# A change to a kernel

A Trainium2 kernel in Tile. Each change is traced through the code before it is run; then its result is given, and at the end why.

## The inputs

From the reference program:

~~~python
D_MODEL = 1024
BATCH = 1
SEQ = 1024
DEPTH = 1
GRID_W = 64
CTX_LEN = 256
MLSTM_HEADS = 4
MLSTM_DH = 128
MLSTM_W = MLSTM_HEADS * MLSTM_DH
MLSTM_CHUNK = 64
QK_CONV = 3
N_GATES = 4 * MLSTM_HEADS
ATTN_HEADS = 8
KV_HEADS = 2
ATTN_DH = 64
ATTN_W = ATTN_HEADS * ATTN_DH
KV_W = KV_HEADS * ATTN_DH
GQA_GROUP = ATTN_HEADS // KV_HEADS
WINDOW = 128
ATTN_BLOCK = 128
ROPE_BASE = 10000.0
ROPE_AXIS_PAIRS = ATTN_DH // 4
MIX_W = MLSTM_W + ATTN_W
IN_SPLITS = (2 * MLSTM_W, 3 * MLSTM_W, 4 * MLSTM_W, 4 * MLSTM_W + N_GATES,
             4 * MLSTM_W + N_GATES + ATTN_W, 4 * MLSTM_W + N_GATES + ATTN_W + KV_W)
IN_COLS = 4 * MLSTM_W + N_GATES + ATTN_W + 2 * KV_W
D_FF = 2816
FFN_CONV = 3
EPS = 1e-6
kernel_name = 'hymba_mlstm_swa_convglu_dit'
_drawn_inputs = setup_inputs
def setup_inputs(seed: int = 0) -> dict:
    key = jax.random.key(seed)
    ks = jax.random.split(key, 20)
    nrm = lambda k, shape, s: jax.random.normal(k, shape, jnp.float32) * s
    f_bias = jnp.linspace(3.0, 6.0, MLSTM_HEADS, dtype=jnp.float32)
    zero_h = jnp.zeros((MLSTM_HEADS,), jnp.float32)
    gate_base = jnp.stack([zero_h, f_bias, zero_h, f_bias]).reshape(-1)
    return {
        'x': nrm(ks[0], (BATCH, SEQ, D_MODEL), 1.0),
        'c': nrm(ks[1], (BATCH, D_MODEL), 1.0),
        'ctx': nrm(ks[2], (BATCH, CTX_LEN, D_MODEL), 1.0),
        'c_ctx': nrm(ks[3], (D_MODEL,), 1.0),
        'w_ada': nrm(ks[4], (DEPTH, D_MODEL, 6 * D_MODEL), 0.5 * D_MODEL ** -0.5),
        'b_ada': nrm(ks[5], (DEPTH, 6 * D_MODEL), 0.02),
        'norm_mix': 1.0 + nrm(ks[6], (DEPTH, D_MODEL), 0.02),
        'norm_ffn': 1.0 + nrm(ks[7], (DEPTH, D_MODEL), 0.02),
        'w_in': nrm(ks[8], (DEPTH, D_MODEL, IN_COLS), D_MODEL ** -0.5),
        'gate_b': gate_base[None, :] + nrm(ks[9], (DEPTH, N_GATES), 0.1),
        'qk_conv_w': nrm(ks[10], (DEPTH, QK_CONV, 2 * MLSTM_W), QK_CONV ** -0.5),
        'qk_conv_b': nrm(ks[11], (DEPTH, 2 * MLSTM_W), 0.02),
        'mlstm_norm': 1.0 + nrm(ks[12], (DEPTH, MLSTM_W), 0.02),
        'attn_sink': nrm(ks[13], (DEPTH, ATTN_HEADS), 0.5),
        'w_out': nrm(ks[14], (DEPTH, MIX_W, D_MODEL), MIX_W ** -0.5),
        'w_up': nrm(ks[15], (DEPTH, D_MODEL, 2 * D_FF), D_MODEL ** -0.5),
        'ffn_conv_w': nrm(ks[16], (DEPTH, FFN_CONV, D_FF), FFN_CONV ** -0.5),
        'ffn_conv_b': nrm(ks[17], (DEPTH, D_FF), 0.02),
        'w_down': nrm(ks[18], (DEPTH, D_FF, D_MODEL), D_FF ** -0.5),
        'final_norm': 1.0 + nrm(ks[19], (D_MODEL,), 0.02),
    }
def setup_inputs(seed=0):
    import zlib
    import numpy as np
    out = dict(_drawn_inputs(seed))
    spreads = {}
    factors = {'ctx': 3.172,
     'norm_mix': 8.0,
     'norm_ffn': 8.0,
     'qk_conv_b': 173.944,
     'mlstm_norm': 32.398,
     'attn_sink': 8.0,
     'ffn_conv_b': 23.414,
     'final_norm': 22.655}
    for name, (base, spread) in spreads.items():
        noise = np.random.default_rng([zlib.crc32(name.encode()), seed]).standard_normal(out[name].shape)
        drawn = base * np.exp(spread * noise) if base else spread * noise
        out[name] = jnp.asarray(drawn.astype(out[name].dtype))
    for name, factor in factors.items():
        out[name] = (out[name] * factor).astype(out[name].dtype)
    return out
~~~

## The kernel

This version passes the check below. Parts that the changes do not touch are left out, as marked.

~~~python
from contextlib import ExitStack
import numpy as np
import concourse.bass as bass
import concourse.tile as tile
from concourse import mybir
F32 = mybir.dt.float32
F32R = mybir.dt.float32r
BF16 = mybir.dt.bfloat16
AF = mybir.ActivationFunctionType
ALU = mybir.AluOpType
AX = mybir.AxisListType
PSUM = bass.MemoryType.PSUM
DRAM = bass.MemoryType.DRAM
P = 128
D = 1024
KT = D // P
SEQ = 1024
CTX = 256
NL = SEQ // P
NC = CTX // P
NCH = NL + NC
H = 4
DH = 128
AH = 8
KVH = 2
ADH = 64
FF = 2816
NF = FF // P
EPS = 1e-6
BIG = 1e30
XW = 272
PB = 6
RATE = 1.4
RATE3 = 0.37
QB = 2
GC = (-1, 1, 3, 5)
NA = 1
LAG = 2
LW3 = 12
FN = 7
TN = 5
SA = 2
LW = 5
WBS = (4, 4, 5, 6)
HB = 2
CUT = 4
MV = ((1, 3), (3,), (1, 3))
SP = {}
# ... lines 49 to 53 left out
NSP = _o
RW = {}
# ... lines 56 to 59 left out
NRW = _o
def build(tc, I, out, dbg=None):
    nc = tc.nc
    dbg = dbg or {}
    V, S, G, T = nc.vector, nc.scalar, nc.gpsimd, nc.tensor
    top = ExitStack()
    cp = top.enter_context(tc.tile_pool(name="cp", bufs=1))
    ident = cp.tile([P, P], F32, name="ident")
    identr = cp.tile([P, P], F32R, name="identr")
    identb = cp.tile([P, P], BF16, name="identb")
    ones = cp.tile([P, P], F32, name="ones")
    amask = cp.tile([P, 2, P], BF16, name="amask")
    nsink = cp.tile([P, AH], F32, name="nsink")
    sp = cp.tile([P, NSP], F32, name="sp")
    ada2 = cp.tile([P, 32], F32, name="ada2")
    scc = cp.tile([P, KT], F32, name="scc")
    eps_t = cp.tile([P, 1], F32, name="eps_t")
    cp.tile([P, 24], F32, name="pad")
    def spc(n, i=0, w=1):
        a = SP[n][0] + i
        return sp[:, a:a + w]
    def rwc(n, i=0, w=None):
        a, b = RW[n]
        return rw[:, a + i:(b if w is None else a + i + w)]
    nc.sync.dma_start(sp[:], I["sp"])
    nc.sync.dma_start(ident[:], I["cst"][:, 0])
    def dump(name, ap):
        if name in dbg:
            nc.sync.dma_start(dbg[name], ap)
    kvp = top.enter_context(tc.tile_pool(name="kvp", bufs=1, space=DRAM))
    kv_d = kvp.tile([NCH, P, 2 * P], F32, name="kv_d")
    q_d = kvp.tile([NL, P, AH, P], F32, name="q_d")
    row_d = kvp.tile([32, P], F32, name="row_d")
    x2_d = [kvp.tile([P, D], F32, name=f"x2_d{b}") for b in range(NL)]
    act_d = [kvp.tile([P, SEQ], F32, name=f"act_d{m}") for m in range(NF)]
    rstk = ExitStack()
    rp = rstk.enter_context(tc.tile_pool(name="rp", bufs=1, side="right"))
    ym = rp.tile([P, NL, 512], F32, name="ym")
    p1 = ExitStack()
    hps = [p1.enter_context(tc.tile_pool(name=f"hp{n}", bufs=1)) for n in range(2)]
    hl = [[hps[n].tile([P, KT, 512], F32R, name=f"hl{n}{i}") for i in range(2)] for n in range(2)]
    cstk = ExitStack()
    sr = cstk.enter_context(tc.tile_pool(name="sr", bufs=2, side="right"))
    hcp = cstk.enter_context(tc.tile_pool(name="hcp", bufs=1, side="right"))
    hc = [hcp.tile([P, KT, CTX], F32R, name=f"hc{i}") for i in range(2)]
    def hsl(part, kt, c):
        if c < NC:
            return hc[part][:, kt, c * P:(c + 1) * P]
        c -= NC
        return hl[c // 4][part][:, kt, c % 4 * P:(c % 4 + 1) * P]
    st = p1.enter_context(tc.tile_pool(name="st", bufs=2))
    def load_split(src, w, rawf=None):
        hi, lo = (st.tile([P, KT, XW], F32R, name=n, tag=n)[:].rearrange("p a b -> p (a b)")[:, :KT * w]
                  .rearrange("p (k f) -> p k f", k=KT) for n in ("wh", "wl"))
        for q in range(2):
            ks = slice(4 * q, 4 * q + 4)
            raw = rawf() if rawf else sr.tile([P, 4, XW], F32, name="wr", tag="wr")
            nc.sync.dma_start(raw[:, :, :w], src[:, ks, :])
            S.copy(hi[:, ks, :w], raw[:, :, :w])
            V.tensor_tensor(out=lo[:, ks, :w], in0=raw[:, :, :w], in1=hi[:, ks, :w].bitcast(F32), op=ALU.subtract)
        return hi, lo
    pdk, pkk, plk, pa_ = (ExitStack() for _ in range(4))
    pd = pdk.enter_context(tc.tile_pool(name="pd", bufs=2, space=PSUM, side="right"))
    pk = pkk.enter_context(tc.tile_pool(name="pk", bufs=1, space=PSUM))
    pl = plk.enter_context(tc.tile_pool(name="pl", bufs=4, space=PSUM))
    xp = p1.enter_context(tc.tile_pool(name="xp", bufs=2))
    gates = xp.tile([P, NCH, 16], F32, name="gates", bufs=1)
    tri = xp.tile([P, 2, P], F32, name="tri", bufs=1)
    bigr = xp.tile([P, 2, P], F32R, name="bigr", bufs=1)
    rw = xp.tile([P, 536], F32, name="rw", bufs=1)
    rope = xp.tile([P, 2, NL, ADH], F32, name="rope", bufs=1)
    p0 = ExitStack()
    xt = p0.enter_context(tc.tile_pool(name="xt", bufs=1))
    xin = p0.enter_context(tc.tile_pool(name="xin", bufs=3))
    xT = xt.tile([P, KT, NCH * P], F32, name="xT")
    ssum = xt.tile([P, NCH], F32, name="ssum")
    rstd = xt.tile([P, NCH], F32, name="rstd")
    sc = xt.tile([P, 2 * KT], F32, name="sc")
    arow = xt.tile([2, 2048], F32, name="arow")
    modG = xt.tile([P, KT, 2], F32, name="modG")
    modS = xt.tile([P, KT, 2], F32, name="modS")
    V.memset(eps_t[:], EPS)
    V.memset(ones[:], 1.0)
    V.tensor_scalar(out=spc("qkc", 0, 32), in0=spc("qkc", 0, 32), scalar1=0.5, scalar2=None, op0=ALU.mult)
    S.activation(sc[:], spc("c", 0, 2 * KT), AF.Silu)
    V.tensor_copy(scc[:], sc[:].rearrange("p (k j) -> p k j", j=2)[:, :, 0])
    def x_tile(c):
        xi = xin.tile([P, D], F32, name="xi", tag="xi")
        src = I["ctx"][c * P:(c + 1) * P, :] if c < NC else I["x"][(c - NC) * P:(c - NC + 1) * P, :]
        nc.sync.dma_start(xi[:], src)
        jk = xin.tile([P, D], BF16, name="jk", tag="jk", bufs=1)
# ... lines 151 to 153 left out
        V.tensor_scalar(out=xi[:], in0=xi[:], scalar1=rstd[:, c:c + 1], scalar2=None, op0=ALU.mult)
        for q in range(2):
            pt = pl.tile([P, 4, P], F32, name="pt", tag="l")
# ... lines 157 to 160 left out
    def bc(ap, n):
        return ap.unsqueeze(2).broadcast_to([ap.shape[0], ap.shape[1], n])
    pas = {}
    def ada_piece(n, q, cut=1):
        if q == 0:
            pas[n] = pd.tile([P, 512], F32, name="pa", tag="d")
        pa = pas[n][:2]
        wt = st.tile([P, KT, XW], F32R, name="wt", tag=("wh", "wl")[q])
# ... lines 169 to 179 left out
    def scalars(half):
        pmt = pl.tile([P, 512], F32, name="pm", tag="l")
        pm = pmt[:, 0:16].rearrange("p (i j c) -> p i j c", i=2, j=4)
        for i in range(2):
            for j in range(4):
                o_ = 1024 * i + 512 * half + j * P
                T.transpose(pm[:, i, j, :], arow[:, o_:o_ + P], ident[:2, :2])
        k4 = slice(4 * half, 4 * half + 4)
        V.tensor_tensor(out=modS[:, k4], in0=pm[:, 0], in1=bc(spc("bsh_a", 4 * half, 4), 2), op=ALU.add)
        V.tensor_tensor(out=modG[:, k4], in0=pm[:, 1], in1=bc(spc("bsc_a", 4 * half, 4), 2), op=ALU.add)
        V.scalar_tensor_tensor(out=modG[:, k4], in0=modG[:, k4], scalar=1.0, in1=bc(spc("nmix", 4 * half, 4), 2),
                               op0=ALU.add, op1=ALU.mult)
    def modulate(half, grp):
        t0, w, j, dst = ((0, 256, 1, hc), (256, 512, 0, hl[0]), (768, 512, 0, hl[1]))[grp]
        for kt in range(4 * half, 4 * half + 4):
            hh = xin.tile([P, 512], F32, name="hh", tag="hh", bufs=HB)
            eng = V if kt % 4 in MV[grp] else G
            eng.tensor_scalar(out=hh[:, :w], in0=xT[:, kt, t0:t0 + w], scalar1=modG[:, kt, j:j + 1],
                              scalar2=modS[:, kt, j:j + 1], op0=ALU.mult, op1=ALU.add)
            S.copy(dst[0][:, kt, 0:w], hh[:, :w])
            V.tensor_tensor(out=dst[1][:, kt, 0:w], in0=hh[:, :w],
                            in1=dst[0][:, kt, 0:w].bitcast(F32), op=ALU.subtract)
# ... lines 202 to 219 left out
    bigf = xin.tile([P, D], F32, name="bigf", tag="xi")[:].rearrange("p (a b c) -> p a b c", a=4, b=2)
# ... lines 221 to 224 left out
    V.tensor_scalar(out=rwc("gain"), in0=rwc("gain"), scalar1=0.5, scalar2=None, op0=ALU.mult)
# ... lines 226 to 229 left out
    V.tensor_scalar(out=nsink[:], in0=rwc("sink"), scalar1=-1.0, scalar2=None, op0=ALU.mult)
    p0.close()
    mstk = ExitStack()
    gp = mstk.enter_context(tc.tile_pool(name="gp", bufs=1))
    qk = mstk.enter_context(tc.tile_pool(name="qk", bufs=2))
    tp = mstk.enter_context(tc.tile_pool(name="tp", bufs=2))
    astk = ExitStack()
    ap2 = astk.enter_context(tc.tile_pool(name="ap2", bufs=2))
    def mm3(ps, st_hi, st_lo, mv_hi, mv_lo, first, last):
        T.matmul(ps, st_hi, mv_hi, start=first, stop=False)
        T.matmul(ps, st_hi, mv_lo, start=False, stop=False)
        T.matmul(ps, st_lo, mv_hi, start=False, stop=last)
    for c in range(NCH):
        px = pd.tile([P, 512], F32, name="px", tag="d")
        for kt in range(KT):
            mm3(px[:, :XW], hsl(0, kt, c), hsl(1, kt, c), wX[0][:, kt, :], wX[1][:, kt, :], kt == 0, kt == KT - 1)
        V.tensor_tensor(out=gates[:, c, :], in0=px[:, 0:16], in1=rwc("gate_b"), op=ALU.add)
        kv = xp.tile([P, 2 * P], F32, name="kv", tag="kv", bufs=3)
        if c < NC:
            S.copy(kv[:], px[:, 16:XW])
        else:
            S.copy(kv[:, P:], px[:, 16 + P:XW])
            kr = xp.tile([P, P], F32, name="kr", tag="kr")
            S.copy(kr[:], px[:, 16:16 + P])
            ta = xp.tile([P, 2, P], F32, name="ta", tag="ta", bufs=1)
# ... lines 255 to 263 left out
    def g80(name, dt=F32):
        return gp.tile([P, 2, NCH, H], dt, name=name)
# ... lines 266 to 269 left out
    rr = gp.tile([40, 2, P], F32, name="rr")
    cm = gp.tile([40, 2, P], F32, name="cm")
    dg = gp.tile([40, 2, 40], F32, name="dg")
# ... lines 273 to 275 left out
    M_ = lf
# ... lines 277 to 279 left out
    def gate_chain():
# ... lines 281 to 283 left out
        V.scalar_tensor_tensor(out=fl(e_), in0=fl(z), scalar=-1.0, in1=fl(z), op0=ALU.mult, op1=ALU.min)
        S.activation(fl(e_), fl(e_), AF.Exp)
        V.tensor_scalar(out=fl(u_), in0=fl(e_), scalar1=2.0, scalar2=None, op0=ALU.add)
        V.reciprocal(fl(u_), fl(u_))
        V.tensor_tensor(out=fl(e_), in0=fl(e_), in1=fl(u_), op=ALU.mult)
        V.tensor_tensor(out=fl(u_), in0=fl(e_), in1=fl(e_), op=ALU.mult)
        V.tensor_scalar(out=fl(pz), in0=fl(u_), scalar1=1.0 / 15, scalar2=None, op0=ALU.mult)
        for k in (13, 11, 9, 7, 5, 3):
            V.scalar_tensor_tensor(out=fl(pz), in0=fl(pz), scalar=1.0 / k, in1=fl(u_), op0=ALU.add, op1=ALU.mult)
        V.scalar_tensor_tensor(out=fl(pz), in0=fl(pz), scalar=1.0, in1=fl(e_), op0=ALU.add, op1=ALU.mult)
        V.tensor_scalar(out=fl(z), in0=fl(z), scalar1=0.0, scalar2=None, op0=ALU.min)
        V.scalar_tensor_tensor(out=fl(lf), in0=fl(pz), scalar=-2.0, in1=fl(z), op0=ALU.mult, op1=ALU.add)
        yield
        pg = pl.tile([P, 512], F32, name="pg", tag="l")
# ... lines 298 to 302 left out
        V.tensor_tensor(out=fl(a_), in0=fl(li), in1=fl(cum), op=ALU.subtract)
        yield
        pr = pl.tile([P, 512], F32, name="pr", tag="l")
# ... lines 306 to 310 left out
        V.tensor_scalar(out=dg[:, 0], in0=ident[:40, :40], scalar1=cm[:, 0, P - 1:P], scalar2=None, op0=ALU.mult)
        V.tensor_scalar(out=dg[:, 1], in0=ident[:40, :40], scalar1=cm[:, 1, 0:1], scalar2=None, op0=ALU.mult)
        yield
        pc = pl.tile([P, 512], F32, name="pc", tag="l")
# ... lines 315 to 325 left out
        V.tensor_tensor(out=fl(M_), in0=fl(m0), in1=fl(cmx), op=ALU.max)
        V.tensor_copy(fl(mh), fl(M_))
        V.tensor_tensor(out=fl(ml), in0=fl(M_), in1=fl(mh).bitcast(F32), op=ALU.subtract)
        V.tensor_tensor(out=fl(gi), in0=fl(m0), in1=fl(M_), op=ALU.subtract)
        S.activation(fl(gi), fl(gi), AF.Exp)
        V.scalar_tensor_tensor(out=fl(gfl), in0=fl(cum), scalar=-1.0, in1=fl(M_), op0=ALU.mult, op1=ALU.subtract)
        V.tensor_scalar(out=fl(gfl), in0=fl(gfl), scalar1=88.0, scalar2=None, op0=ALU.min)
        S.activation(fl(gfl), fl(gfl), AF.Exp)
        V.tensor_tensor(out=fl(gw), in0=fl(a_), in1=fl(me), op=ALU.subtract)
        S.activation(fl(gw), fl(gw), AF.Exp)
        V.tensor_scalar(out=fl(gw), in0=fl(gw), scalar1=float(DH) ** -0.5, scalar2=None, op0=ALU.mult)
        V.tensor_tensor(out=fl(gd), in0=fl(m0), in1=fl(me), op=ALU.subtract)
        S.activation(fl(gd), fl(gd), AF.Exp)
        yield
    def conv(dst, ps, w, cb):
        S.activation(dst, ps[:, :w], AF.Identity, bias=spc("qkc", cb + 3), scale=spc("qkc", cb + 1))
        V.scalar_tensor_tensor(out=dst[:, 1:w], in0=ps[:, 0:w - 1], scalar=spc("qkc", cb), in1=dst[:, 1:w],
                               op0=ALU.mult, op1=ALU.add)
        V.scalar_tensor_tensor(out=dst[:, 0:w - 1], in0=ps[:, 1:w], scalar=spc("qkc", cb + 2), in1=dst[:, 0:w - 1],
                               op0=ALU.mult, op1=ALU.add)
    def silu(dst, ps, w):
        S.activation(ps[:, :w], dst, AF.Tanh)
        V.scalar_tensor_tensor(out=dst, in0=ps[:, :w], scalar=1.0, in1=dst, op0=ALU.add, op1=ALU.mult)
    marks = []
    def heads():
        return (qk.tile([P, NCH * P], F32, name="kT", tag="kT"), qk.tile([P, SEQ], F32, name="qT", tag="qT"),
                qk.tile([P, NCH, DH + 1], F32, name="va", tag="va"))
    def dense(h, wkq, wvo, kT, qT, va):
        def kq(which):
            pp = pk.tile([P, SEQ], F32, name="pp", tag="pp")
            pc_ = pd.tile([P, 512], F32, name="pc_", tag="d") if which == 0 else None
# ... lines 357 to 378 left out
        def vo(b):
            pv = pd.tile([P, 512], F32, name="pv", tag="d")
            for kt in range(KT):
                mm3(pv[:, :256], hsl(0, kt, NC + b), hsl(1, kt, NC + b), wvo[0][0][:, kt, :256], wvo[0][1][:, kt, :256],
                    kt == 0, kt == KT - 1)
                if kt % 2:
                    yield 0.64
            S.copy(va[:, NC + b, 0:DH], pv[:, 0:DH])
            marks.append(V.tensor_copy(ym[:, b, h * DH:(h + 1) * DH], pv[:, DH:2 * DH]).ins)
            while later:
                silu(*later.pop())
# ... lines 390 to 393 left out
        pc_ = pd.tile([P, 512], F32, name="pc_", tag="d")
# ... lines 395 to 399 left out
        vct = xp.tile([P, CTX], F32, name="vct", tag="kv", bufs=3)
# ... lines 401 to 404 left out
        pt = pl.tile([P, 512], F32, name="pt", tag="l")
# ... lines 406 to 417 left out
    def mlstm(h, kT, qT, va):
        cbk = tp.tile([P, NL, DH + 1], F32, name="cbk", tag="cbk", bufs=1)
        kwf = tp.tile([P, NCH - 1, DH], F32, name="kwf", tag="kwf", bufs=1)
        hid = tp.tile([P, NL, DH], F32, name="hid", tag="hid", bufs=1)
        hss = tp.tile([P, NL], F32, name="hss", tag="hss")
# ... lines 423 to 426 left out
        def tr(c):
            pn = pl.tile([P, 512], F32, name="pn", tag="l")
            T.transpose(pn[:, 0:P], kT[:, c * P:(c + 1) * P], ident[:])
            kwb = None
            if c != NC:
                kwb = tp.tile([P, DH], F32, name="kwb", tag="kwb", bufs=3)
                kins[0] = S.activation(kwb[:], pn[:, 0:P], AF.Copy, scale=g1(gw, 1, c)).ins
            if c < NCH - 1:
                V.tensor_scalar(out=kwf[:, c], in0=pn[:, 0:P], scalar1=g1(gw, 0, c), scalar2=None, op0=ALU.mult)
            return pn, kwb
# ... lines 437 to 441 left out
        for i, c in enumerate(order[1][:-1]):
# ... lines 443 to 448 left out
            if c == 1:
                nx = tp.tile([P, E1], F32, name="cst", tag="cst")[:]
# ... lines 451 to 471 left out
        def step(c, ps):
            T.matmul(ps, kwf[:, c], va[:, c], start=True, stop=True)
            nx = tp.tile([P, E1], F32, name="cst", tag="cst")
            if cf[0] is None:
                V.tensor_copy(nx[:], ps)
            else:
                V.scalar_tensor_tensor(out=nx[:], in0=cf[0], scalar=g1(gd, 0, c), in1=ps, op0=ALU.mult, op1=ALU.add)
            cf[0] = nx[:]
        def first(c):
            b = c - NC
            dm = tp.tile([P, 4, P], F32R, name="dm", tag="dm")
# ... lines 483 to 485 left out
            pe = pl.tile([P, 512], F32, name="pe", tag="l")
# ... lines 487 to 491 left out
            ee = tp.tile([P, 2, P], F32, name="ee", tag="ee")
# ... lines 493 to 497 left out
        def second(c, ee):
            b = c - NC
            qs = qT[:, b * P:(b + 1) * P]
            pj = pl.tile([P, 512], F32, name="pj", tag="l")
            pi = pl.tile([P, 512], F32, name="pi", tag="l")
# ... lines 503 to 508 left out
            nm = tp.tile([P, 2, E1], F32, name="nm", tag="nm")
# ... lines 510 to 512 left out
            dn = tp.tile([P, 2], F32, name="dn", tag="dn")
# ... lines 514 to 520 left out
        for c in range(NC):
            pn = pl.tile([P, 512], F32, name="pn", tag="l")
# ... lines 523 to 532 left out
        def finish():
            S.activation(hss[:], hss[:], AF.Sqrt, bias=eps_t[:], scale=1.0 / DH)
            V.reciprocal(hss[:], hss[:])
            for b in range(NL):
                V.scalar_tensor_tensor(out=yv[:, b], in0=hid[:, b], scalar=hss[:, b:b + 1], in1=yv[:, b],
                                       op0=ALU.mult, op1=ALU.mult)
# ... lines 539 to 542 left out
    onesr = gp.tile([P, P], F32R, name="onesr")
    V.tensor_copy(onesr[:], ones[:])
    def ada_second(n):
        acc = ap2.tile([P, 512], F32, name="acc", tag="acc")
        for kt in range(KT):
            w2 = ap2.tile([P, 512], F32, name="w2", tag="w2")
# ... lines 549 to 555 left out
        pq = pl.tile([P, 512], F32, name="pq", tag="l")
        for j in range(4):
            T.matmul(pq[:, j:j + 1], acc[:, j * P:(j + 1) * P], ones[:, 0:1], start=True, stop=True)
        V.tensor_tensor(out=ada2[:, 4 * n:4 * n + 4], in0=pq[:, 0:4], in1=spc("b2", 4 * n, 4), op=ALU.add)
        yield
    def ada_next():
        if ada_todo:
            g = ada_second(ada_todo.pop(0))
            next(g)
            if ada_prev:
                next(ada_prev.pop())
            ada_prev.append(g)
        elif ada_prev:
            next(ada_prev.pop())
    def row(i):
        return row_d[8 * i:8 * i + 8, :].rearrange("(o a) b -> o (a b)", o=1).broadcast_to([P, D])
    def kprep(c):
        kb = xp.tile([P, KVH, 2, ADH], F32, name="kb", tag="kv", bufs=3)
        for i in range(2):
            nc.sync.dma_start(kb[:, :, i], kv_d[c][:, 0:P].rearrange("p (g e) -> p g e", g=KVH))
        yield
        pt = pO.tile([P, 512], F32, name="po", tag="o") if c % 2 else pU.tile([P, 2 * P], F32, name="u", tag="u")
        for g in range(KVH):
            T.transpose(pt[:, g * P:(g + 1) * P], kb[:, g].rearrange("p a e -> p (a e)"), ident[:])
        pv = pt[:, 0:256].rearrange("p (g s) -> p g s", g=KVH)
        hi, lo = (kT2[i][:, :, c * P:(c + 1) * P] for i in range(2))
        S.copy(hi, pv)
        V.tensor_tensor(out=lo, in0=pv, in1=hi.bitcast(F32), op=ALU.subtract)
    def qproj(i, b):
        px = pd.tile([P, 512], F32, name="px", tag="d")
# ... lines 586 to 590 left out
        if i == 0:
            zs.append(pq.tile([P, 2, 2 * P], F32, name="z", tag="p_", bufs=PB, padded_shape=[P, 2, 320]))
        qt = zs[b][:, i]
        S.activation(qt, px[:, :256], AF.Copy, scale=float(ADH) ** -0.5)
        ta = xp.tile([P, 2 * P], F32, name="ta3", tag="ta", bufs=1)
        q4 = qt.rearrange("p (h e) -> p h e", h=4)
        rp_ = lambda j: rope[:, j, b].unsqueeze(1).broadcast_to([P, 4, ADH])
        G.tensor_tensor(out=ta[:].rearrange("p (h e) -> p h e", h=4), in0=q4, in1=rp_(1), op=ALU.mult)
        V.tensor_tensor(out=q4, in0=q4, in1=rp_(0), op=ALU.mult)
        tv = ta[:].rearrange("p (a s j) -> p a s j", s=2, j=16)
        qv = qt.rearrange("p (a s j) -> p a s j", s=2, j=16)
        G.tensor_tensor(out=qv[:, :, 0], in0=qv[:, :, 0], in1=tv[:, :, 1], op=ALU.subtract)
        G.tensor_tensor(out=qv[:, :, 1], in0=qv[:, :, 1], in1=tv[:, :, 0], op=ALU.add)
    def qtrans(i, b):
        qs = pq.tile([P, 4, 2, ADH], F32R, name="qs", tag="qs", bufs=3)
        qh = zs[b][:, i].rearrange("p (h e) -> p h e", h=4)
        S.copy(qs[:, :, 0], qh)
        V.tensor_tensor(out=qs[:, :, 1], in0=qh, in1=qs[:, :, 0].bitcast(F32), op=ALU.subtract)
        yield
        pt = pl.tile([P, 512], F32, name="pt", tag="l")
        for j in range(4):
            T.transpose(pt[:, j * P:(j + 1) * P].bitcast(F32R), qs[:, j].rearrange("p a e -> p (a e)"), identr[:])
        QT = pq.tile([P, 4, P], F32R, name="QTo", tag="QTo", bufs=2)
        S.copy(QT[:], pt[:].rearrange("p (j q) -> p j q", j=4))
        nc.sync.dma_start(q_d[b][:, 4 * i:4 * i + 4, :], QT[:].bitcast(F32))
    def load_wo(kt, eng, pool, tag=None):
        raw = wm.tile([P, D], F32, name="wor", tag="wor", bufs=2)
        nc.sync.dma_start(raw[:], I["w_out"][kt * P:(kt + 1) * P, :])
        eng.tensor_tensor(out=raw[:], in0=raw[:], in1=rga[:], op=ALU.mult)
        hi, lo = (w4(F32R, "wo4") if tag else pool.tile([P, D], F32R, name=f"wo{n}{kt}") for n in "hl")
        S.copy(hi[:], raw[:])
        V.tensor_tensor(out=lo[:], in0=raw[:], in1=hi[:].bitcast(F32), op=ALU.subtract)
        return hi, lo
    def load_vv(k):
        raw = wm.tile([P, D], F32, name="wor", tag="wor", bufs=2)
        rv = raw[:, 0:5 * P].rearrange("p (c e) -> p c e", c=5)
        nc.sync.dma_start(rv, kv_d[5 * k:5 * k + 5, :, P:].rearrange("c p e -> p c e"))
        rv = rv.rearrange("p c (g e) -> p c g e", g=KVH)
        vh, vl = (vv[:, 5 * k:5 * k + 5, :, j * ADH:(j + 1) * ADH] for j in range(2))
        S.copy(vh, rv)
        V.tensor_tensor(out=vl, in0=rv, in1=vh.bitcast(F32), op=ALU.subtract)
    QTs = {}
    def load_q(b):
        QTs[b] = wm.tile([P, AH, P], F32R, name="QT", tag="QT", bufs=2)
        return nc.sync.dma_start(QTs[b][:].bitcast(F32), q_d[b]).ins
    zs, wos, kgens, loads = [], [], [], []
    qpend = []
    def push(g):
        next(g)
        qpend.append(g)
        if len(qpend) > LAG:
            next(qpend.pop(0), 0)
    qseq = [(i, b) for h_ in range(2) for i in range(2) for b in range(4 * h_, 4 * h_ + 4)]
    def qgen():
        for t, (i, b) in enumerate(qseq):
            yield from qproj(i, b)
            if t:
                push(qtrans(*qseq[t - 1]))
            for _ in range(-(-len(kgens) // max(2 * NL - 1 - t, 1))):
                push(kgens.pop(0))
            if loads:
                loads.pop(0)()
            if t == 2 * NL - 2:
                load_q(0)
# ... lines 655 to 670 left out
    for h in range(H):
# ... lines 672 to 674 left out
        else:
            wq = [load_split(I["w_q"][0], 256)]
            late = lambda: wq.append(load_split(I["w_q"][1], 256, lambda: pq.tile([P, 4, 256], F32, name="wr", tag="rga")))
# ... lines 678 to 680 left out
            prw = pl.tile([P, 512], F32, name="prw", tag="l")
            T.transpose(prw[:32, 0:P], ada2[:], ident[:])
            arw = ap2.tile([P, 512], F32, name="arw", tag="w2")
# ... lines 684 to 687 left out
            pq = rstk.enter_context(tc.tile_pool(name="pq", bufs=1, side="right"))
# ... lines 689 to 692 left out
        with tc.manual_schedule(engines={mybir.EngineType.PE}):
            rate = RATE if nh else RATE3
            for n, _ in enumerate(mlstm(h, *cur)):
                if n == (LW if nh else LW3):
                    late()
                    if h == H - 1:
                        rga = pq.tile([P, D], F32, name="rga", tag="rga")
# ... lines 700 to 709 left out
            if nh is None:
                mstk.close()
                plk.close()
                pl = pT = pa_.enter_context(tc.tile_pool(name="pT", bufs=2, space=PSUM))
                pO = pa_.enter_context(tc.tile_pool(name="pO", bufs=1, space=PSUM))
                pU = pa_.enter_context(tc.tile_pool(name="pU", bufs=1, space=PSUM))
                wm = rstk.enter_context(tc.tile_pool(name="wm", bufs=1, side="right"))
                kT2 = [wm.tile([P, KVH, NCH * P], F32R, name=f"kT2{i}") for i in range(2)]
                vv = wm.tile([P, NCH, KVH, P], F32R, name="vv")
# ... lines 719 to 729 left out
    yp = p2.enter_context(tc.tile_pool(name="yp", bufs=1))
    yTa = yp.tile([P, 4, SEQ], F32, name="yTa")
    wop = p2.enter_context(tc.tile_pool(name="wop", bufs=1))
    pb_ = ExitStack()
    t3 = pb_.enter_context(tc.tile_pool(name="t3", bufs=2, reuse_waits="tile"))
    xs = {}
    lastk = ExitStack()
    lw = lastk.enter_context(tc.tile_pool(name="lw", bufs=6))
    w4 = lambda dt, n: lw.tile([P, D], dt, name=n, tag="w4")
    x2t = lambda: lw.tile([P, D], F32, name="x2", tag="x2", bufs=2)
    t2 = pa_.enter_context(tc.tile_pool(name="t2", bufs=2))
    def wout_m(b):
        pt = pT.tile([P, 512], F32, name="pt", tag="l")
# ... lines 743 to 745 left out
        ph = t2.tile([P, 512], F32R, name="ymh", tag="ymh", bufs=1)
        pl_ = t2.tile([P, 512], F32R, name="yml", tag="yml", bufs=1)
        S.copy(ph[:], pt[:])
        yield
        V.tensor_tensor(out=pl_[:], in0=pt[:], in1=ph[:].bitcast(F32), op=ALU.subtract)
# ... lines 751 to 753 left out
        for n in range(2):
            ns = slice(512 * n, 512 * n + 512)
            po = pO.tile([P, 512], F32, name="po", tag="o")
# ... lines 757 to 764 left out
    def wout_f(b):
        bs = slice(b * P, (b + 1) * P)
        yh = t2.tile([P, 4, P], F32R, name="yh", tag="ymh", bufs=1)
        yl = t2.tile([P, 4, P], F32R, name="yl", tag="yml", bufs=1)
        xb = t3.tile([P, D], F32, name="x2", tag="x2")
# ... lines 770 to 773 left out
        V.tensor_tensor(out=yl[:], in0=yTa[:, :, bs], in1=yh[:].bitcast(F32), op=ALU.subtract)
        yield
        for n in range(2):
            ns = slice(512 * n, 512 * n + 512)
            po = pO.tile([P, 512], F32, name="po", tag="o")
# ... lines 779 to 785 left out
    class Pair:
        def __init__(self, b, g, r):
            self.b, self.g, self.r = b, g, r
            self.lb, self.hb = max(b - 1, 0), min(b + 1, NL - 1)
            self.nb = self.hb - self.lb + 1
            self.nk = CTX + self.nb * P
            self.nkb = 2 + self.nb
            self.h0 = 4 * g + 2 * r
            self.nm, self.ss = (t2.tile([P, 2], F32, name=n, tag=n, bufs=4) for n in ("nm2", "ss"))
            self.p, self.sv, self.pt, self.ph, self.pl = [None] * 2, [None] * 2, [None] * 3, [None] * 3, [None] * 3
        def S(self, j):
            b, g, nb = self.b, self.g, self.nb
            QT = QTs[b]
            h = self.h0 + j
            sps = pSs[j][0].tile([P, 1024], F32, name="sps", tag=pSs[j][1])
# ... lines 801 to 811 left out
        def mxo(self, j):
            V.tensor_reduce(out=self.nm[:, j:j + 1], in_=self.sv[j], axis=AX.X, op=ALU.max, negate=True)
            V.tensor_tensor(out=self.nm[:, j:j + 1], in0=self.nm[:, j:j + 1], in1=nsink[:, self.h0 + j:self.h0 + j + 1],
                             op=ALU.min)
        def ex(self, j):
            self.p[j] = pq.tile([P, 640], F32, name="p_", tag="p_", bufs=PB)
            S.activation(self.p[j][:, :self.nk], self.sv[j], AF.Exp, bias=self.nm[:, j:j + 1], scale=1.0,
                         accum_out=self.ss[:, j:j + 1])
        def nrm(self):
            sk = t2.tile([P, 2], F32, name="sk", tag="sk", bufs=4)
            V.tensor_tensor(out=sk[:], in0=self.nm[:], in1=nsink[:, self.h0:self.h0 + 2], op=ALU.subtract)
            S.activation(sk[:], sk[:], AF.Exp)
            V.tensor_tensor(out=self.ss[:], in0=self.ss[:], in1=sk[:], op=ALU.add)
            V.reciprocal(self.ss[:], self.ss[:])
            for j in range(2):
                w = slice(0, self.nk)
                G.tensor_scalar(out=self.p[j][:, w], in0=self.p[j][:, w], scalar1=self.ss[:, j:j + 1],
                                scalar2=1.0, op0=ALU.mult, op1=ALU.mult)
        def kr(self, i):
            return range(2 * i, min(2 * i + 2, self.nkb))
        def tr(self, i):
            if not self.kr(i):
                return
            self.pt[i] = pT.tile([P, 512], F32, name="pt", tag="l")
            for kk, kb in enumerate(self.kr(i)):
                for j in range(2):
                    T.transpose(self.pt[i][:, (2 * kk + j) * P:(2 * kk + j + 1) * P], self.p[j][:, kb * P:(kb + 1) * P],
                                ident[:])
        def hi(self, i):
            w = len(self.kr(i)) * 2 * P
            if w:
                self.ph[i] = pq.tile([P, 512], F32R, name="ph", tag="qs", bufs=3)
                S.copy(self.ph[i][:, :w], self.pt[i][:, :w])
        def lo(self, i):
            w = len(self.kr(i)) * 2 * P
            if w:
                self.pl[i] = pq.tile([P, 512], F32R, name="pl_", tag="QTo", bufs=2)
                V.tensor_tensor(out=self.pl[i][:, :w], in0=self.pt[i][:, :w], in1=self.ph[i][:, :w].bitcast(F32),
                                op=ALU.subtract)
        def pv(self, i):
            if i == 0:
                self.u = pU.tile([P, 2 * P], F32, name="u", tag="u")
            last = self.nkb - 1
            for m, part in enumerate((self.ph, self.pl)):
                for kk, kb in enumerate(self.kr(i)):
                    c = kb if kb < NC else self.lb + kb
                    T.matmul(self.u[:], vv[:, c, self.g], part[i][:, kk * 2 * P:(kk + 1) * 2 * P],
                             start=kb + m == 0, stop=kb == last and m == 1)
        def y1(self):
            self.ut = t2.tile([P, P], F32, name="ut", tag="ut", bufs=2)
            S.copy(self.ut[0:64], self.u[64:128, 0:P])
            S.copy(self.ut[64:128], self.u[0:64, P:2 * P])
        def y2(self):
            u, ut = self.u, self.ut
            yf = yTa[:, 2 * self.g + self.r, self.b * P:(self.b + 1) * P]
            V.tensor_tensor(out=yf[0:64], in0=u[0:64, 0:P], in1=ut[0:64], op=ALU.add)
            V.tensor_tensor(out=yf[64:128], in0=u[64:128, P:2 * P], in1=ut[64:128], op=ALU.add)
# ... lines 869 to 876 left out
    pSs = [(pk, "pp"), (pa_.enter_context(tc.tile_pool(name="pS", bufs=1, space=PSUM, side="right")), "s")]
    pairs = [(b, g, r) for b in range(NL) for g in range(KVH) for r in range(2)]
    live = {}
    fill = [wout_m(b) for b in range(1, NL)] + [wout_f(b) for b in range(NA)]
    rate = (13 * 7 + 12 * NA) / (8.0 * (len(pairs) + 2))
    null = type("N", (), {"__getattr__": lambda s, n: (lambda *a: None)})()
    for t in range(len(pairs) + 2):
        blk, sub = divmod(t, 4)
        if sub == 0 and blk < NL:
            if blk + 1 < NL:
                lq = load_q(blk + 1)
            for kt in range(4, 8):
                if WBS[kt - 4] == blk:
                    with tc.issue_after(lq):
                        wos.append(load_wo(kt, G, wop))
        def slot(k=1.0):
            global_debt[0] += rate * k
            while fill and global_debt[0] >= 1.0:
                global_debt[0] -= 1.0
                try:
                    next(fill[0])
                except StopIteration:
                    fill.pop(0)
# ... lines 900 to 903 left out
        A = live.get(t, null)
        B = live.get(t - 1, null)
        C = live.get(t - 2, null)
# ... lines 907 to 909 left out
        C.tr(0)
        C.hi(0)
        A.mxo(0)
        slot()
        C.lo(0)
        A.S(1)
        slot()
        A.ex(0)
        C.tr(1)
        C.hi(1)
        A.mxo(1)
        slot()
        C.lo(1)
        C.pv(0)
        slot()
        A.ex(1)
        C.tr(2)
        C.hi(2)
        slot()
        C.lo(2)
        C.pv(1)
        slot()
# ... lines 932 to 944 left out
    eW = top.enter_context(tc.tile_pool(name="eW", bufs=1, side="right", reuse_waits="tile"))
    hbp = rst2.enter_context(tc.tile_pool(name="hbp", bufs=1, side="right", reuse_waits="tile"))
    hB = [hbp.tile([P, 7, 4, 512], F32R, name=f"hB{i}") for i in range(2)]
    tbk = ExitStack()
    tbp = tbk.enter_context(tc.tile_pool(name="tbp", bufs=1, side="right", reuse_waits="tile"))
    B11, B21, B22, T1, T2, T3, T4 = range(7)
    def split2(hi, lo, src):
        S.copy(hi, src)
        V.tensor_tensor(out=lo, in0=src, in1=hi.bitcast(F32), op=ALU.subtract)
    er = eW.tile([P, 2, 512], F32, name="er")
    e0 = [eW.tile([P, 2, 512], F32R, name=f"e0{n}") for n in "hl"]
    nc.sync.dma_start(er[:], I["w_up"][0, :, 0:2].rearrange("p q k f -> p q (k f)"))
    split2(e0[0][:], e0[1][:], er[:])
    flat = lambda a: a[:].rearrange("p a b -> p (a b)")
    pu = ExitStack()
    pA = pu.enter_context(tc.tile_pool(name="pA", bufs=2, space=PSUM, reuse_waits="tile"))
    pTk = ExitStack()
    pT = pTk.enter_context(tc.tile_pool(name="pT2", bufs=4, space=PSUM, reuse_waits="tile"))
    pOk = ExitStack()
    pO = pOk.enter_context(tc.tile_pool(name="pO2", bufs=2, space=PSUM, reuse_waits="tile"))
    ys, hns, rs, pts, raws, tbs = ({} for _ in range(6))
    sub = lambda e, o, x, y: e.tensor_tensor(out=o, in0=x, in1=y, op=ALU.subtract)
    yslice = lambda b: yTa[:, :, b * P:(b + 1) * P]
    def ysplit_h(b, eng=G):
        ys[b] = [t3.tile([P, 4, P], F32R, name=f"y{n}", tag=f"y{n}", bufs=3 if n == "h" else 2) for n in "hl"]
        eng.copy(ys[b][0][:], yslice(b)) if eng is S else eng.tensor_copy(ys[b][0][:], yslice(b))
    def ysplit_l(b):
        sub(V, ys[b][1][:], yslice(b), ys[b][0][:].bitcast(F32))
    def load_x(b):
        xs[b] = t3.tile([P, D], F32, name="x2", tag="x2")[:]
        nc.sync.dma_start(xs[b], x2_d[b][:])
    def wout_n(b, n):
        ns = slice(512 * n, 512 * n + 512)
        po = pO.tile([P, 512], F32, name="po", tag="o")
        yh, yl = ys[b]
        for kt in range(4):
            mm3(po[:], yh[:, kt], yl[:, kt], wos[4 + kt][0][:, ns], wos[4 + kt][1][:, ns], kt == 0, kt == 3)
        return lambda: V.tensor_tensor(out=xs[b][:, ns], in0=po[:], in1=xs[b][:, ns], op=ALU.add)
    def sq(b, n):
        if n == 0:
            hns[b] = t3.tile([P, D], F32, name="hn", tag="hn")
            rs[b] = t3.tile([P, 3], F32, name="r2", tag="r2")
        ns = slice(512 * n, 512 * n + 512)
        S.activation(hns[b][:, ns], xs[b][:, ns], AF.Square, accum_out=rs[b][:, n:n + 1])
        if n == 0:
            V.tensor_scalar(out=rs[b][:, 2:3], in0=rs[b][:, 0:1], scalar1=1.0 / D, scalar2=EPS, op0=ALU.mult, op1=ALU.add)
        else:
            S.activation(rs[b][:, 0:1], rs[b][:, 1:2], AF.Sqrt, bias=rs[b][:, 2:3], scale=1.0 / D)
    def norm_b(b, halves=False):
        V.reciprocal(rs[b][:, 0:1], rs[b][:, 0:1])
        if halves:
            S.activation(hns[b][:, 0:512], xs[b][:, 0:512], AF.Copy, scale=rs[b][:, 0:1])
            V.tensor_scalar(out=hns[b][:, 512:D], in0=xs[b][:, 512:D], scalar1=rs[b][:, 0:1], scalar2=None, op0=ALU.mult)
        else:
            S.activation(hns[b][:], xs[b], AF.Copy, scale=rs[b][:, 0:1])
    def trans(b):
        w = 2 if b == 4 else 4
        pts[b] = [pT.tile([P, 4, P], F32, name="pt", tag="t") for _ in range(KT // w)]
        for kt in range(KT):
            T.transpose(pts[b][kt // w][:, kt % w], hns[b][:, kt * P:(kt + 1) * P], ident[:])
    def evac(b):
        w = KT // len(pts[b])
        raws[b] = (tbp.tile([P, 2, 4, P], F32, name="raw00") if b == 0 else
                   er[:].rearrange("p a (k t) -> p a k t", k=4) if b == 4 else
                   tbp.tile([P, 2, 4, P], F32, name="raw", tag=f"raw{b // 4}", bufs=2 - b // 4))
        for kt in (4, 5, 6, 7, 0, 1, 2, 3) if b == 4 else range(KT):
            ga, sh = ada2[:, 16 + kt:17 + kt], ada2[:, 8 + kt:9 + kt]
            o, i_ = raws[b][:, kt // 4, kt % 4], pts[b][kt // w][:, kt % w]
            if kt // w % 2 == 0:
                S.activation(o, i_, AF.Identity, bias=sh, scale=ga)
            else:
                V.tensor_scalar(out=o, in0=i_, scalar1=ga, scalar2=sh, op0=ALU.mult, op1=ALU.add)
    def split(eng, b, blk, w, src):
        ts = slice(b % 4 * P, b % 4 * P + P)
        hi, lo = (hB[i][:, blk:blk + w, :, ts] for i in range(2))
        S.copy(hi, src)
        sub(eng, lo, src, hi.bitcast(F32))
    def sum1(b):
        sub(V, raws[b - 4][:, 0], raws[b][:, 0], raws[b - 4][:, 0])
    def sum2(b):
        tbs[b] = tbp.tile([P, 1, 4, P], F32, name="tb", tag="tb", bufs=2)
        sub(V, tbs[b][:, 0], raws[b][:, 1], raws[b - 4][:, 0])
    def sum34(b):
        sub(G, raws[b][:, 0], raws[b][:, 1], raws[b][:, 0])
        sub(G, raws[b - 4][:, 1], raws[b - 4][:, 1], tbs[b][:, 0])
    split_t1 = lambda b: split(V, b, T1, 1, raws[b - 4][:, 0:1])
    split_t2 = lambda b: split(V, b, T2, 1, tbs[b][:])
    def split34(b):
        split(V, b, T3, 1, raws[b][:, 0:1])
        split(V, b, T4, 1, raws[b - 4][:, 1:2])
    def prod(ps, wt, j, blk, first, last, kts=range(4)):
        for kt in kts:
            ks = slice(kt * P, kt * P + P)
            for (sw, part) in ((0, 0), (0, 1), (1, 0)):
                T.matmul(ps[:], wt[sw][:, j, ks], hB[part][:, blk, kt, :], start=first and kt == 0 and sw + part == 0,
                         stop=last and kt == 3 and sw == 1, skip_group_check=not first)
    load_x(1)
    order = [1, 5, 2, 6, 3, 7, 4]
# ... lines 1043 to 1047 left out
    ysplit_l(1)
    sq(0, 0)
    sq(0, 1)
    norm_b(0)
    load_x(5)
    late = None
    last = order[-1]
    for i, b in enumerate(order):
        prev = order[i - 1] if i else None
        pp = order[i - 2] if i > 1 else 0 if i == 1 else None
        add0 = wout_n(b, 0)
        if prev is not None:
            sq(prev, 1)
        if pp is not None:
            evac(pp)
        if prev is not None:
            norm_b(prev)
        if i + 2 < len(order):
# ... lines 1066 to 1068 left out
        if pp is not None and pp < 4:
            split(V if b == last else G, pp, B11, 2, raws[pp][:])
        if late and b != last:
            late()
            late = None
        add0()
        sq(b, 0)
        if pp is not None and pp >= 4:
            sum1(pp)
            sum2(pp)
            sum34(pp)
            split(V, pp, B22, 1, raws[pp][:, 1:2])
            split_t1(pp)
            split_t2(pp)
            late = lambda a=pp: split34(a)
        add1 = wout_n(b, 1)
        trans(prev if i else 0)
        add1()
        nc.sync.dma_start(x2_d[b][:], xs[b])
        if i + 2 < len(order):
            load_x(order[i + 2])
    ps_a = pA.tile([P, 512], F32, name="pa", tag="a")
    prod(ps_a, e0, 0, B11, True, True)
    sq(4, 1)
    norm_b(4, True)
    late()
    evac(7)
# ... lines 1096 to 1098 left out
    a0p = top.enter_context(tc.tile_pool(name="a0p", bufs=1, reuse_waits="tile"))
    ar0 = a0p.tile([P, 512], F32, name="ar0")
    a0 = [a0p.tile([P, 512], F32R, name=f"a0{n}") for n in "hl"]
    f = ExitStack()
    fr = f.enter_context(tc.tile_pool(name="fr", bufs=1, reuse_waits="tile"))
    fw = f.enter_context(tc.tile_pool(name="fw", bufs=5, reuse_waits="tile"))
    add = lambda e, o, x, y: e.tensor_tensor(out=o, in0=x, in1=y, op=ALU.add)
    def load_R(m):
        R = fr.tile([P, 7, 512], F32, name="R", tag="R")
        nc.sync.dma_start(R[:, 0:4], I["w_up"][m].rearrange("p q k f -> p q (k f)"))
        return R
    def wsplit(R, i, w, eng=V):
        wt = [fw.tile([P, w, 512], F32R, name=f"w{n}{w}", tag=f"w{n}{w}", bufs=5 if w == 2 else 2) for n in "hl"]
        S.copy(wt[0][:], R[:, i:i + w])
        sub(eng, wt[1][:], R[:, i:i + w], wt[0][:].bitcast(F32))
        return wt
    def load_up(m):
        R = load_R(m)
        add(V, R[:, 4], R[:, 3], R[:, 2])
        sub(V, R[:, 5], R[:, 4], R[:, 0])
        sub(G, R[:, 3], R[:, 0], R[:, 3])
        sub(G, R[:, 6], R[:, 1], R[:, 5])
        return [wsplit(R, 0, 2), wsplit(R, 4, 2), wsplit(R, 2, 2), wsplit(R, 6, 1)]
    R = load_R(0)
    add(G, R[:, 4], R[:, 3], R[:, 2])
    sub(G, R[:, 5], R[:, 4], R[:, 0])
    sub(G, R[:, 6], R[:, 1], R[:, 5])
    ps_a2 = pA.tile([P, 512], F32, name="pa2", tag="a")
    prod(ps_a2, e0, 1, B21, True, True, (0, 1))
    trans(4)
    prod(ps_a2, e0, 1, B21, True, True, (2, 3))
    split(V, 7, B22, 1, raws[7][:, 1:2])
    sum1(7)
    wB = wsplit(R, 6, 1, V)
    evac(4)
    split(V, 4, B22, 1, raws[4][:, 1:2])
    sum1(4)
    wS = wsplit(R, 4, 2, G)
# ... lines 1137 to 1143 left out
    pB = pu.enter_context(tc.tile_pool(name="pB", bufs=6, space=PSUM, reuse_waits="tile"))
    newp = lambda pool, n, t: pool.tile([P, 512], F32, name=n, tag=t)
    ps0 = {n: newp(pB, "p" + n, "b") for n in "fcbed"}
    prod(ps0["f"], wB, 0, B22, True, True)
    prod(ps0["c"], wS, 0, T1, True, True)
    prod(ps0["b"], wS, 1, T2, True, True)
    sub(G, R[:, 3], R[:, 0], R[:, 3])
    sum34(7)
    sum34(4)
    wA = wsplit(R, 2, 2, V)
    split34(7)
    split34(4)
    prod(ps0["e"], wA, 1, T3, True, True)
    prod(ps0["d"], wA, 0, T4, True, True)
    fence.__exit__(None, None, None)
    tbk.close()
    fs = f.enter_context(tc.tile_pool(name="fs", bufs=2, reuse_waits="tile"))
    def upm(m, W):
        w = lambda i: spc("ffc", 4 * m + i)
        h1, h2_ = slice(0, 512), slice(512, 1024)
        u2 = fs.tile([P, 512], F32, name="u2", tag="u2")
        u3 = fs.tile([P, 512], F32, name="u3", tag="u3", bufs=1)
        av = fs.tile([P, SEQ], F32, name="av", tag="av", bufs=1)
        vt = fs.tile([P, 512], F32, name="vt", tag="vt", bufs=1)
        tt = fs.tile([P, SEQ], F32, name="tt", tag="tt")
        if m == 0:
            a, (c_, b_, f_, e_, d_) = ar0, (ps0[n] for n in "cbfed")
            u2b = fs.tile([P, 512], F32, name="u2b", tag="u2")
            S.copy(ar0[:], ps_a[:])
            add(V, u2[:], b_[:], ar0[:])
            add(V, ar0[:], ps_a2[:], ar0[:])
            add(V, u2b[:], f_[:], u2[:])
            add(V, u3[:], e_[:], u2[:])
# ... lines 1177 to 1179 left out
        else:
            sn = fs.tile([P, 512], F32, name="sn", tag="sn")
            a = newp(pA, "pa", "a")
            prod(a, W[0], 0, B11, True, True)
            S.copy(sn[:], a[:])
            c_, b_ = newp(pB, "pc", "b"), newp(pB, "pb", "b")
            prod(b_, W[1], 1, T2, True, True)
            add(V, u2[:], b_[:], sn[:])
            prod(c_, W[1], 0, T1, True, True)
            e_ = newp(pB, "pe", "b")
            prod(e_, W[2], 1, T3, True, True)
            add(V, u3[:], e_[:], u2[:])
            add(V, av[:, h2_], c_[:], u3[:])
            prod(a, W[0], 1, B21, False, True)
            d_ = newp(pB, "pd", "b")
            prod(d_, W[2], 0, T4, True, True)
            add(V, av[:, h1], d_[:], u3[:])
            prod(c_, W[3], 0, B22, False, True)
            add(V, vt[:], c_[:], u2[:])
        S.activation(tt[:], av[:], AF.Identity, bias=w(3), scale=w(1))
        V.scalar_tensor_tensor(out=tt[:, 1:], in0=av[:, 0:SEQ - 1], scalar=w(0), in1=tt[:, 1:], op0=ALU.mult, op1=ALU.add)
        V.scalar_tensor_tensor(out=tt[:, 0:SEQ - 1], in0=av[:, 1:], scalar=w(2), in1=tt[:, 0:SEQ - 1], op0=ALU.mult,
                               op1=ALU.add)
        S.activation(tt[:], tt[:], AF.Gelu_apprx_tanh)
        V.tensor_tensor(out=tt[:, h1], in0=a[:], in1=tt[:, h1], op=ALU.mult)
        G.tensor_tensor(out=tt[:, h2_], in0=vt[:], in1=tt[:, h2_], op=ALU.mult)
        return nc.sync.dma_start(act_d[m][:], tt[:]).ins
    def fetch(m, half, raw, wd, ar, ac):
        nc.sync.dma_start(raw, I["w_down"][m * P:(m + 1) * P, :])
        split2(wd[0], wd[1], raw)
        nc.sync.dma_start(ar[:], act_d[m][:, 512 * half:512 * half + 512])
        split2(ac[0][:], ac[1][:], ar[:])
        return wd, ac
    W = None
    for m in range(NF):
        nW = load_up(m + 1) if m + 1 < NF else None
        stored = upm(m, W)
        W = nW
        if m == NF - 3:
            wd0, ac0 = fetch(0, 0, flat(er), [flat(e) for e in e0], ar0, a0)
    f.close()
    rst2.close()
    g = ExitStack()
    gr = g.enter_context(tc.tile_pool(name="gr", bufs=4, reuse_waits="tile"))
    gw = g.enter_context(tc.tile_pool(name="gw", bufs=8, reuse_waits="tile"))
    go = g.enter_context(tc.tile_pool(name="go", bufs=2, reuse_waits="tile"))
    gfr = go.tile([P, D], F32, name="gfr", bufs=1)
    fnr = go.tile([P, D], F32, name="fnr", bufs=1)
    def load_dn(m, half):
        if m + half == 0:
            return wd0, ac0
        raw = gr.tile([P, D], F32, name="dr", tag="dr")
        wd = [gw.tile([P, D], F32R, name=f"d{n}", tag=f"d{n}") for n in "hl"]
        ar = gr.tile([P, 512], F32, name="ar", tag="ar")
        ac = [gw.tile([P, 512], F32R, name=f"a{n}", tag=f"a{n}") for n in "hl"]
        return fetch(m, half, raw[:], [w[:] for w in wd], ar, ac)
    HEAD, TAIL = 4, 5
    def finale(b, acc, last):
        xb = go.tile([P, D], F32, name="x2", tag="x2")
        with tc.issue_after(stored):
            nc.sync.dma_start(xb[:], x2_d[b][:])
        jk = go.tile([P, D], F32, name="jk2", tag="jk2", bufs=1)
        r2 = go.tile([P, 2], F32, name="r2", tag="r2")
        o = go.tile([P, D], F32, name="o", tag="o")
        for n in range(2):
            ns = slice(512 * n, 512 * n + 512)
            V.tensor_tensor(out=o[:, ns], in0=acc[n][:], in1=gfr[:, ns], op=ALU.mult)
            V.tensor_tensor(out=o[:, ns], in0=o[:, ns], in1=xb[:, ns], op=ALU.add)
            if last:
                S.activation(jk[:, ns], o[:, ns], AF.Square, accum_out=r2[:, n:n + 1])
        if last:
            G.tensor_tensor(out=r2[:, 0:1], in0=r2[:, 0:1], in1=r2[:, 1:2], op=ALU.add)
        else:
            S.activation(jk[:], o[:], AF.Square, accum_out=r2[:, 0:1])
        S.activation(r2[:, 0:1], r2[:, 0:1], AF.Sqrt, bias=eps_t[:], scale=1.0 / D)
        V.reciprocal(r2[:, 0:1], r2[:, 0:1])
        for ns in ((slice(0, 512), slice(512, D)) if last else (slice(0, D),)):
            V.scalar_tensor_tensor(out=o[:, ns], in0=o[:, ns], scalar=r2[:, 0:1], in1=fnr[:, ns], op0=ALU.mult, op1=ALU.mult)
            nc.sync.dma_start(out[b * P:(b + 1) * P, ns], o[:, ns])
    for half in range(2):
        accs, wds = {}, {}
        def mm(b, m):
            if m not in wds:
                wds[m] = load_dn(m, half)
            wd, ac = wds[m]
            if b not in accs:
                accs[b] = [(pA if 2 * b + n >= 6 else pB).tile([P, 512], F32, name="pd_", tag="a" if 2 * b + n >= 6 else "b")
                           for n in range(2)]
            js = slice(b * P, b * P + P)
            for n in range(2):
                ns = slice(512 * n, 512 * n + 512)
                mm3(accs[b][n][:], ac[0][:, js], ac[1][:, js], wd[0][:, ns], wd[1][:, ns], m == 0, m == NF - 1)
# ... lines 1272 to 1282 left out
        for m in range(NF - TAIL, NF):
            if m not in wds:
                wds[m] = load_dn(m, half)
        for b in range(4):
# ... lines 1287 to 1320 left out
    def put(n, a):
        sp[:, SP[n][0]:SP[n][1]] = a
# ... lines 1323 to 1352 left out
def kernel(**inputs):
# ... lines 1354 to 1358 left out
    for n, a in packed.items():
        a = np.ascontiguousarray(a)
        arrays[f"in_{n}_dram"] = a
        aps[n] = nc.dram_tensor(f"in_{n}_dram", a.shape, mybir.dt.from_np(a.dtype), kind="ExternalInput").ap()
    o = nc.dram_tensor("out_0_dram", (SEQ, D), F32, kind="ExternalOutput").ap()
# ... lines 1364 to 1368 left out
~~~

## The check

Each version is built for the chip and then run in the instruction-level simulator with its race detector on. The run must end, and the outputs must be finite and agree with the reference within bounds. A version can fail by a data race, a semaphore race, a deadlock, NaN or inf, wrong values, a read of memory that it has not written, or a refusal by the build. The simulator fills memory that was never written with NaN and refuses most reads of bytes that still belong to an earlier tile. Tile gives a tile its slot at its first write; tiles of one tag take their slots in the order in which the code first writes them, while other ready work may be reordered; a deadlock over slots is found when the kernel is built.

## Change 1, to the kernel above

~~~diff
--- before.py
+++ after.py
@@ -1014,11 +1014,12 @@
                 S.activation(o, i_, AF.Identity, bias=sh, scale=ga)
             else:
                 V.tensor_scalar(out=o, in0=i_, scalar1=ga, scalar2=sh, op0=ALU.mult, op1=ALU.add)
-    def split(eng, b, blk, w, src):
+    def split(eng, b, blk, w, src, defer=False):
         ts = slice(b % 4 * P, b % 4 * P + P)
         hi, lo = (hB[i][:, blk:blk + w, :, ts] for i in range(2))
         S.copy(hi, src)
-        sub(eng, lo, src, hi.bitcast(F32))
+        rest = lambda: sub(eng, lo, src, hi.bitcast(F32))
+        return rest if defer else rest()
     def sum1(b):
         sub(V, raws[b - 4][:, 0], raws[b][:, 0], raws[b - 4][:, 0])
     def sum2(b):
@@ -1066,13 +1067,14 @@
             ysplit_h(order[i + 2])
         if i + 1 < len(order):
             ysplit_l(order[i + 1])
-        if pp is not None and pp < 4:
-            split(V if b == last else G, pp, B11, 2, raws[pp][:])
-        if late and b != last:
+        lo = split(V if b == last else G, pp, B11, 2, raws[pp][:], True) if pp is not None and pp < 4 else None
+        add0()
+        sq(b, 0)
+        if lo:
+            lo()
+        if late:
             late()
             late = None
-        add0()
-        sq(b, 0)
         if pp is not None and pp >= 4:
             sum1(pp)
             sum2(pp)
@@ -1089,10 +1091,10 @@
             load_x(order[i + 2])
     ps_a = pA.tile([P, 512], F32, name="pa", tag="a")
     prod(ps_a, e0, 0, B11, True, True)
+    evac(7)
     sq(4, 1)
     norm_b(4, True)
-    late()
-    evac(7)
+    trans(4)
     pOk.close()
     pb_.close()
     p2.close()
@@ -1124,9 +1126,7 @@
     sub(G, R[:, 5], R[:, 4], R[:, 0])
     sub(G, R[:, 6], R[:, 1], R[:, 5])
     ps_a2 = pA.tile([P, 512], F32, name="pa2", tag="a")
-    prod(ps_a2, e0, 1, B21, True, True, (0, 1))
-    trans(4)
-    prod(ps_a2, e0, 1, B21, True, True, (2, 3))
+    prod(ps_a2, e0, 1, B21, True, True)
     split(V, 7, B22, 1, raws[7][:, 1:2])
     sum1(7)
     wB = wsplit(R, 6, 1, V)
~~~

### Trace

1. The diff, in order.
   - Hunk 1: `split` gains `defer=False`. The low-half subtraction becomes a lambda `rest`, which is returned or called. It touches `hB[0]`, `hB[1]` and the `raws` and `tbs` sources.
   - Hunk 2, loop body: the B11 split (`blk` 0, `w` 2) issues its `S.copy` as before, but its low half now follows `add0()` and `sq(b, 0)`. `late()` also moves after these and loses the `b != last` guard. It touches `hB`, the `raw0`/`raw1` tags, `po` and `hn`.
   - Hunk 3, after the loop: `late()` goes, `evac(7)` moves before `sq(4, 1)`, and `trans(4)` moves to just before `pOk.close()`. It touches `raw1` (one slot), pool `pT2` tag `t` (four banks) and `hns[4]`.
   - Hunk 4: the two half calls of `prod(ps_a2, ...)` around `trans(4)` become one. It touches bank `ps_a2` of `pA`.

2. The helper. `hi, lo` are locals of each `split` call, so the closure keeps its own APs, engine and source. Non-deferred callers such as `split34` run `rest()` and ignore the result. `rest` reads `hi` after `S.copy(hi, src)` has been recorded, so Tile sees the write first. Does the new outer name `lo` in `build` capture anything? `load_split`, `kprep`, `load_wo` and `split` assign their own, `split2` takes it as a parameter, and `Pair.lo` is an attribute. No function depends on the outer one. `sub` is the subtract lambda by then, replacing the earlier loop integer from `divmod`. Closed.

3. The loop by hand, with `order = [1, 5, 2, 6, 3, 7, 4]`, as (i: b, prev, pp):
   - 0: 1, None, None.
   - 1: 5, 1, 0.
   - 2: 2, 5, 1.
   - 3: 6, 2, 5.
   - 4: 3, 6, 2.
   - 5: 7, 3, 6.
   - 6: 4, 7, 3.

   `late` is set when pp >= 4, at i=3 (for 5) and i=5 (for 6). Before the change it ran at i=4, was skipped at i=6 by `b != last`, and ran after the loop. Now it runs at i=4 and i=6 and is reset to `None` each time. Is any `split34` lost or called as `None`? At i=3 and i=5 the test `if late` sees `None`. At i=6 pp is 3, so nothing sets it again. Each of blocks 5 and 6 gets exactly one `split34`, and the removed call has no work left.

4. The deferred low half runs at pp = 0, 1, 2, 3, that is at i=1, 2, 4, 6. Can its source be overwritten first? `sum1(pp)` overwrites `raws[pp-4][:, 0]`:
   - `raws[1]` is changed by `sum1(5)` at i=3, and its low half was issued at i=2.
   - `raws[2]` is changed by `sum1(6)` at i=5, and its low half was issued at i=4.
   - `raws[3]` is changed by `sum1(7)` after the loop, and its low half was issued at i=6.
   - `raws[0]` is changed by `sum1(4)` later still.

   Between the `S.copy` and its low half only `add0()` and `sq(b, 0)` intervene. They touch `po`, `xs[b]`, `hns[b]` and `rs[b]`, none of them `raws` or `hB`. The consumer `prod(ps_a, e0, 0, B11, ...)` comes after i=6 in program order, so the low half of block 3 (on V, as b is `last`) is a tracked read-after-write dependency for the matmuls.

5. Slots of `raw1`, one buffer: `bufs=2 - b // 4` gives 1 for b = 5, 6, 7.
   - `evac(6)` at i=5 takes the slot of `raws[5]`, whose last reader is `split34(5)` at i=4. Its move within i=4 still leaves it before i=5.
   - `evac(7)` takes the slot of `raws[6]`. Is a reader of `raws[6]` written after it? `split34(6)` now stands in i=6 and `evac(7)` after the loop, so the reader comes first. Had `late()` stayed after the earlier `evac(7)`, one slot would have been needed twice; the removed guard prevents that.

6. Slots of `raw0`, two buffers, for b = 1, 2, 3. `evac(3)` at i=6 takes the slot of `raws[1]`, last read by `split(V, 5, T4, 1, raws[1][:, 1:2])` at i=4. `split34(6)` at i=6 runs after `evac(3)` and reads `raws[2]`, which sits in the other slot. Tag `tb`, with two buffers: `tbs[5]` and `tbs[6]` are fully read by `sum34` and `split_t2` at i=3 and i=5, while `split34` does not read `tb`. Closed.

7. `split34(6)` depends on G: `sum34(6)` at i=5 writes `raws[6][:, 0]` and `raws[2][:, 1]`. The V subtraction at i=6 waits for G and for the S copy. G's work at i=6 has no `ysplit_h`, because `i + 2 < len(order)` is false, and the low half there uses V. Nothing G must finish waits on a later V instruction, so there is no cycle.

8. `evac(7)` before `sq(4, 1)`. It reads `pts[7]`, written by `trans(prev)` with prev 7 at i=6, and `len(pts[7])` is 2, so `w` is 4. `sq(4, 1)` needs `xs[4]` from `add1()` and `rs[4]` from `sq(4, 0)`, both in i=6. The two are independent; either order is sound.

9. `trans(4)` earlier. Does it find four banks in `pT2`? `w = 2` for b = 4 makes four tiles of tag `t`, with `bufs=4`. The previous holders are `pts[3]` (two tiles, made at i=5, read by `evac(3)` at i=6) and `pts[7]` (two tiles, made at i=6, read by `evac(7)`). Both evacuations are now written before `trans(4)`, so the PE waits on S and V work that needs nothing later from PE: `evac(7)` needs only `trans(7)`. Its other input, `hns[4]`, is written by `norm_b(4, True)`, both halves, just above. There PE waits for S and V, whose `sq(4, 1)` needs the earlier `wout_n(4, 1)` matmuls. No wait points forward.

10. Pool closings. `hns[4]` lies in `t3`, whose stack is `pb_`; `trans(4)` now reads it before `pb_.close()` instead of after. That moves the read ahead of the opening of `a0p`, `fr` and `fw`. `pT2` remains in use until `evac(4)`, unchanged in position, which reads four tiles with `w = 2`. `evac(4)` writes `er`, whose last reader was `split2` at the start; `e0` is a separate tile, so the still pending `ps_a2` matmuls are untouched. Some lines between `wS` and `pB` are left out, but neither the banks held there nor the order of `evac(4)` changes.

11. The merged `prod`. With `kts=range(4)` the first matmul has `start` at `kt == 0`, `sw + part == 0`; `stop` comes at `kt == 3`, `sw == 1`. The two half calls gave the same twelve matmuls in the same order. The Trainium skill's PSUM page says `first_mm` clears bits over the bank it writes; the transposes write other tiles' banks, so removing the interleave changes no partial sum. `B21` needs block 1 of all four time slices, written by the `w = 2` splits through i=6.

12. Forecast. The riskiest new access is `evac(7)` writing the single `raw1` slot earlier; `if late: late()` at i=6 places the last read of `raws[6]` before it. The second is `trans(4)` taking all four `pT2` banks, closed by `evac(3)` and `evac(7)` standing before it. Every moved read keeps its writer in front, no buffer grows, and the arithmetic is the same. The version is expected to pass.

Verdict before the run: it passes the check (chance of passing: 94 in 100).

### Result

The version passed the check.

## Why change 1 passed

A near version deadlocked:

~~~text
DeadlockException: Deadlock detected!
Tile raw_8370 (needed by I-8371, InstActivation from kernel.py::1014) is waiting for a slot of tag 'raw1' of pool 'tbp' (bufs=1); all of that tag's slots are held by raw_8246.
Tile R_8559 (needed by I-8560, InstDMACopy from kernel.py::1111) is waiting for a slot of tag 'R' (without tag= or offset=, a tile's tag is its name) of pool 'fr' (bufs=1); all of that tag's slots are held by R_8416.
If the tiles on a line above must be live at the same time, raise bufs= for their tag or give some of them another tag.
  line 1365, in kernel: with tile.TileContext(nc) as tc:
~~~

From that version to this one:

~~~diff
--- before.py
+++ after.py
@@ -1073,5 +1073,5 @@
         if lo:
             lo()
-        if late and b != last:
+        if late:
             late()
             late = None
@@ -1095,5 +1095,4 @@
     sq(4, 1)
     norm_b(4, True)
-    late()
     trans(4)
     pOk.close()
~~~

The tightest place is tag `raw1`, which has `bufs=2 - b // 4`, so one slot for b = 5, 6 and 7. `evac(7)` first writes `raws[7]` and needs that slot, so every reader of `raws[6]` must be able to finish first. The last of them is `split34(6)`, which reads `raws[6][:, 0:1]`. `late` is set to it at i=5, where pp is 6, and `if late:` runs it at i=6, inside the loop and before `evac(7)`.

The near version had `if late and b != last:`, which skipped i=6 because b is 4, the last. `late()` then stood after `norm_b(4, True)`, with `evac(7)` already written ahead of it. Its message fits: an `InstActivation` needs `raw_8370`, waiting for the only `raw1` slot, held by `raw_8246`. Line 1014 is the `S.activation` of `evac`, and the differing lines move only the last reader of `raws[6]`, so these are `raws[7]` and `raws[6]`; the message itself prints generated names. The second line, on `R`, is likely a consequence: the next `load_R` waits for a tile whose work sits behind the stalled chain.

The rule, from the code, the slot rule and the message: a one-slot tag passes on only when its earlier tile's readers can all run without the next tile's writer. Why other ready work could not run ahead is not fully printed, since the lines around `fence` are left out.

The trace in hindsight. The forecast was right. Step 5 decided it: it places `split34(6)` before `evac(7)` and says what a later `late()` would break, as the near version shows. Step 9 is loosely worded: "`evac(7)` needs only `trans(7)`" holds for the PE work still pending there; it also needs the `raw1` slot that `raws[6]` holds until `split34(6)`, plus `ada2`. Step 5 had covered the slot, so the outcome stands. Recounted and sound: the (b, prev, pp) table, two `raw0` slots, four `pT2` tiles for b = 4, two for `pts[7]`, and twelve matmuls in the merged `prod`. Step 10 touches left-out lines between `wS` and `pB`. The pass settles, for this build and simulator run, the doubts over the deferred low half and the earlier `trans(4)`; on a chip, not run.

To carry over. When a change moves a tile's first write earlier under a tag with one slot, check that the last reader of the tag's previous tile, deferred closures included, is written ahead of it. A guard that skips the closure on the last trip counts as moving that reader.
